# A change to a kernel

A Trainium2 kernel in raw Bass. Each change is traced through the code before it is run; then its result is given, and at the end why.

## The inputs

From the reference program:

~~~python
D_MODEL = 1024
BATCH = 1
SEQ = 512
DEPTH = 1
HEAD_DIM = 64
N_HEADS = D_MODEL // HEAD_DIM
N_HEADS_A = N_HEADS // 2
N_HEADS_B = N_HEADS - N_HEADS_A
DILATED_CONFIGS = ((128, 1), (512, 4), (2048, 16))
BLOCK = 128
KV_RANK = D_MODEL // 8
IDX_HEADS = 8
IDX_DIM = 64
IDX_SCALE = (IDX_HEADS * IDX_DIM) ** -0.5
TOPK_MAX = 256
D_FF = -(-8 * D_MODEL // (3 * 256)) * 256
EPS = 1e-6
SPLITS = (N_HEADS_A * HEAD_DIM, N_HEADS_A * HEAD_DIM, N_HEADS_A * HEAD_DIM,
          N_HEADS_B * HEAD_DIM, KV_RANK,
          IDX_HEADS * IDX_DIM, IDX_DIM, IDX_HEADS)
D_IN = sum(SPLITS)
D_MIX = 2 * D_MODEL
D_CONV = D_MIX // 2
D_LRU = D_MIX - D_CONV
CONV_GROUPS = 8
LRU_HEADS = 8
LRU_HEAD_DIM = D_LRU // LRU_HEADS
CONV_KERNEL = 31
SHORT_CONV = 4
LRU_C = 8.0
D_IN_2 = 3 * D_CONV + 2 * D_LRU
_drawn_inputs = setup_inputs
def setup_inputs(seed=0):
    out = dict(first_inputs(seed))
    for name, value in second_inputs(seed + 1).items():
        if name != "x":
            out[name + "_2"] = value
    return out
def setup_inputs(seed=0):
    import zlib
    import numpy as np
    out = dict(_drawn_inputs(seed))
    spreads = {}
    factors = {'b_ada': 3.321,
     'g_attn': 3.475,
     'kv_norm_g': 8.0,
     'g_ffn': 8.0,
     'dw_b_2': 6.475,
     'cln_g_2': 3.789,
     'cln_b_2': 8.0,
     'pw2_b_2': 7.011,
     'br_2': 46.048,
     'bi_2': 8.0}
    for name, (base, spread) in spreads.items():
        noise = np.random.default_rng([zlib.crc32(name.encode()), seed]).standard_normal(out[name].shape)
        drawn = base * np.exp(spread * noise) if base else spread * noise
        out[name] = __import__('jax').numpy.asarray(drawn.astype(out[name].dtype))
    for name, factor in factors.items():
        out[name] = (out[name] * factor).astype(out[name].dtype)
    return out
~~~

## The kernel

This version passes the check below. Parts that the changes do not touch are left out, as marked.

~~~python
from contextlib import ExitStack
import concourse.bass as bass
from concourse import mybir
F32 = mybir.dt.float32
F32R = mybir.dt.float32r
ALU = mybir.AluOpType
ACT = mybir.ActivationFunctionType
P = 128
T = 512
TT = T // P
D = 1024
KD = D // P
# ... lines 13 to 19 left out
NCOL = 256
CONV = 31
SHORT = 4
PADV, PADL = CONV - 1, SHORT - 1
# ... lines 24 to 26 left out
N_IN = len(W_IN_COLS)
C_OUT = N_IN
# ... lines 29 to 39 left out
ADA_PAIRS = ((0, 4), (1, 5), (2, 6), (3, 7))
# ... lines 41 to 85 left out
VECS = [("b_ada", 48), ("mod_b_2", 24), ("g_attn", 8), ("g_ffn", 8), ("g_final", 8), ("norm_g_2", 8),
        ("final_g_2", 8), ("cln_g_2", 8), ("cln_b_2", 8), ("pw2_b_2", 8), ("sc_b_2", 8), ("dw_b_2", 8),
        ("br_2", 8), ("bi_2", 8), ("lam_2", 8), ("sc_w_2", 32), ("pad", 48), ("dw_w_2", 248)]
VROW = {}
_at = 0
# ... lines 91 to 97 stand in the diff
        offset = [nc.sbuf_base + (-nc.sbuf_base) % 64]
        def fixed(name, shape, dt=F32, at=None):
            n = 4
            for s in shape[1:]:
                n *= s
            if at is None:
                at = offset[0]
                offset[0] += (n + 63) // 64 * 64
                assert offset[0] <= nc.sbuf_usable_end, (name, offset[0])
            return nc.alloc_sbuf_tensor_at(name, shape, dt, offset=at), at
        def sem(name):
            return ctx.enter_context(nc.semaphore(name))
        xT, _ = fixed("xT", [P, KD, T])
        act_hi, at_hi = fixed("act_hi", [P, KD, T], F32R)
        act_lo, at_lo = fixed("act_lo", [P, KD, T], F32R)
        w_stage = [fixed(f"w_stage{b}", [P, KD, NCOL])[0] for b in range(2)]
        w_hi = [fixed(f"w_hi{b}", [P, KD, NCOL], F32R)[0] for b in range(2)]
        w_lo = [fixed(f"w_lo{b}", [P, KD, NCOL], F32R)[0] for b in range(2)]
        tmp = [fixed(f"tmp{b}", [P, T])[0] for b in range(4)]
        rstd, _ = fixed("rstd", [P, T])
        ident, _ = fixed("ident_sb", [P, P])
        ones, _ = fixed("ones", [P, P])
        vcol, _ = fixed("vcol", [P, 512])
# ... lines 121 to 124 left out
        eps, _ = fixed("eps", [P, 1])
# ... lines 126 to 128 left out
        cols, _ = fixed("norm_columns", [P, 8, TT], at=at_negmax)
# ... lines 130 to 132 left out
        nothing, _ = fixed("nothing", [P, 8], at=at_expinv)
# ... lines 134 to 146 left out
        x_nat, _ = fixed("x_nat", [P, TT, D], at=at_qa)
# ... lines 148 to 171 left out
        x_sq, _ = fixed("x_squared", [P, TT, D], at=at_lo)
        ada_row = [ada_acc[o % 2][:, o // 2 % 2, :] for o in range(4)]
        wiT, _ = fixed("wiT", [P, T], at=at_comb[0])
        vrow, _ = fixed("vrow", [P, 4, P], at=at_wuv)
# ... lines 176 to 197 left out
        psum = ctx.enter_context(nc.psum_tensor("bank", [P, 8, 512], F32))
        bank = [psum[:, b, :] for b in range(8)]
# ... lines 200 to 208 left out
        s_vec = sem("vector_rows_loaded")
        s_x = [sem(f"x_loaded{t}") for t in range(TT)]
        s_late = sem("head_weights_loaded")
        s_lruw = sem("lru_weights_loaded")
        s_stage = [sem(f"w_stage_loaded{b}") for b in range(2)]
        s_hi = sem("w_hi_ready")
        s_lo = sem("w_lo_ready")
        s_wused = sem("w_used")
# ... lines 217 to 228 left out
        s_cact = sem("c_act_ready")
        s_vt = sem("vectors_turned")
        s_vcol = sem("vcol_ready")
        s_xt = sem("x_turned")
# ... lines 233 to 238 stand in the diff
        s_gsqused = sem("gained_squares_added")
        s_col = sem("column_sums_ready")
        s_mq = sem("second_mean_square_ready")
        s_diag = sem("diagonal_ready")
        s_diag1 = sem("second_diagonal_ready")
        s_spread = sem("rstd_spread")
# ... lines 245 to 251 left out
        s_acc = sem("in_acc_ready")
# ... lines 253 to 320 left out
        s_yclo = sem("yc_lo_ready")
        s_lam = sem("lam_step")
        s_lama = sem("lam_act")
        s_ot = sem("out_turned")
# ... lines 325 to 344 stand in the diff
            return (tmp + [rstd])[b][:].rearrange("p (s c) -> p s c", s=2)
        def ada_wait(engine, c):
            engine.wait_ge(s_ada[ADA_BUF[c]], 16 * ada_use(c))
        def w_cols(w, k0, kn, c0):
            return w.rearrange("(k p) c -> p k c", p=P)[:, k0:k0 + kn, bass.ds(c0, NCOL)]
        @block.sync
        def _(sp):
            def w_dma(n, src, half=None):
                b = n % 2 if half is None else half[0]
                if half is None:
                    if n >= 2:
                        sp.wait_ge(s_lo, n - 1)
                else:
                    sp.wait_ge(s_lo, n - 1)
                kn, cn = src.shape[1], src.shape[2]
                sp.dma_start(w_stage[b][:, 0:kn, 0:cn], src).then_inc(s_stage[b], 16)
            def ada_dma(c):
# ... lines 362 to 367 left out
                elif ADA_BUF[c] == 3:
                    sp.wait_ge(s_xt, KD)
                w, j = (a["w_ada"], c) if c < ADA1 else (a["mod_w_2"], c - ADA1)
                src = w.rearrange("(p t) c -> p t c", t=KD)[:, :, j * NCOL:(j + 1) * NCOL]
                sp.dma_start(ada_stage[c][:], src).then_inc(s_ada[ADA_BUF[c]], 16)
            sp.dma_start(c_sb[:, 0, :], a["c"].rearrange("o (p t) -> (o p) t", t=KD)).then_inc(s_c, 16)
            sp.dma_start(c_sb[:, 1, :], a["c_2"].rearrange("o (p t) -> (o p) t", t=KD)).then_inc(s_c, 16)
            sp.dma_start(ident[:], a["ident"]).then_inc(s_ident, 16)
            for t in range(TT):
                sp.dma_start(x_nat[:, t, :], a["x"][t * P:(t + 1) * P, :]).then_inc(s_x[t], 16)
# ... lines 378 to 397 left out
            for n in range(N_IN - 4):
                if ADA_FIRST + 4 + n < ADA_ATT:
                    ada_dma(ADA_FIRST + 4 + n)
                if n == 3:
                    sp.wait_ge(s_vt, 1)
# ... lines 403 to 419 left out
            with sp.Fori(2, KF // 2 + 2) as j:
# ... lines 421 to 423 left out
                sp.dma_start(ada2_stage[:], a["mod_w_2"].rearrange("(p t) c -> p t c", t=KD)[
                    :, :, bass.ds(j * NCOL + (ADA_LOOP - ADA1 - 2) * NCOL, NCOL)]).then_inc(s_adaloop, 16)
            def late_dma(b):
                c = ADA_LATE[b]
                w, j = (a["w_ada"], c) if c < ADA1 else (a["mod_w_2"], c - ADA1)
                sp.dma_start(late_stage[b][:], w.rearrange("(p t) c -> p t c", t=KD)[:, :, j * NCOL:(j + 1) * NCOL]).then_inc(
                    s_late_ada[b], 16)
            for n in range(12):
# ... lines 432 to 436 left out
                if n == 1:
                    sp.wait_ge(s_wused, C_DOWN)
# ... lines 439 to 453 left out
            for s in range(2 * TT):
                half, t = divmod(s, TT)
                cols = slice(half * D // 2, (half + 1) * D // 2)
                sp.wait_ge(s_on, s + 1)
                sp.dma_start(out[t * P:(t + 1) * P, cols], o_nat[:, t, cols]).then_inc(s_out, 16)
            sp.wait_ge(s_out, 16 * 2 * TT)
        @block.gpsimd
        def _(pool):
            def lo(n, b):
                pool.wait_ge(s_hi, n + 1)
                nc.gpsimd.tensor_tensor(w_lo[b][:], w_stage[b][:], w_hi[b][:].bitcast(F32),
                                        ALU.subtract).then_inc(s_lo, 1)
            slopes = [2.0 ** (-8.0 * (g + 1.0) / 16) for g in range(16)]
            def make_table(g):
# ... lines 468 to 475 left out
                m = nc.gpsimd.tensor_scalar(table[g % 4][:], dist[:], float(slopes[2 * h + kind]), 0.0, ALU.mult, ALU.add)
                if kind == 0:
                    m.then_inc(s_tabm, 1)
# ... lines 479 to 485 stand in the diff
                    make_table(0)
                    make_table(1)
                if n == C_OUT - 1:
# ... lines 489 to 492 left out
            for h in range(NH):
                make_table(NH + h)
                pool.wait_ge(s_tab, NH + h + 1)
                for i in range(TT):
# ... lines 497 to 502 left out
                    if i == 0:
                        nc.gpsimd.tensor_tensor(comb[s % 2][:, 0:n], t, causal[:, 0, :], ALU.add).then_inc(s_comb, 1)
                    else:
                        nc.gpsimd.tensor_tensor(comb[s % 2][:, 0:n], t, work[i][:], ALU.add).then_inc(s_comb, 1)
# ... lines 507 to 516 left out
            for p in range(KD // 2):
# ... lines 518 to 523 left out
                for k in (2 * p, 2 * p + 1):
                    pool.wait_ge(s_lhi, k + 1)
                    nc.gpsimd.tensor_tensor(lru_lo[:, k, 0:T], hidden[k % 2][:], lru_hi[:, k, :].bitcast(F32),
                                            ALU.subtract).then_inc(s_llo, 1)
# ... lines 528 to 531 left out
        def _(pe):
            def chunk_ready(n):
                pe.wait_ge(s_lo, n + 1)
            def normed_parts(j, k):
                pe.wait_ge(s_alo, KD * j + k + 1)
            def tile(dst, b, cols, n_k, rhs_hi, rhs_lo, first=True, last=True, wait=None, halfway=None):
# ... lines 538 to 547 left out
            def abreast(tiles, j, ks=range(KD)):
                for k in ks:
                    normed_parts(j, k)
                    for dst, b, cols, ready in tiles:
                        wh, wl = w_hi[b][:, k, cols], w_lo[b][:, k, cols]
                        pe.matmul(dst, wh, act_hi[:, k, :], start=(k == 0), stop=False)
                        pe.matmul(dst, wh, act_lo[:, k, :], start=False, stop=False)
                        mm = pe.matmul(dst, wl, act_hi[:, k, :], start=False, stop=(k == KD - 1))
                        if k == KD - 1:
                            mm.then_inc(ready, 1)
            def tile_tokens(dst, b, cols, t, wait=None):
# ... lines 559 to 582 left out
            def spread(more=None):
                pe.wait_ge(s_diag, TT * (norms[0] + 1))
                mm = pe.matmul(bank[4][:], ones[:], rstd[:], start=True, stop=True).then_inc(s_spread, 1)
                if more is not None:
                    pe.wait_ge(s_diag1, TT)
                    pe.matmul(bank[5][:], ones[:], more[:], start=True, stop=True).then_inc(s_spread1, 1)
# ... lines 589 to 606 left out
            def ada_rows(o):
# ... lines 608 to 611 left out
                for t in range(KD):
                    r = 32 * (t % 4)
                    mm = pe.matmul(bank[5 + o % 2][r:r + 1, 0:NCOL], c_act[:, 0, t:t + 1], ada_stage[c][:, t, :],
# ... lines 615 to 623 left out
            def ada_pair(j):
                ada_rows(2 * j)
                ada_rows(2 * j + 1)
                ada_turn(2 * j)
# ... lines 628 to 647 stand in the diff
            hi = lambda k: act_hi[:, k, :]
            lo = lambda k: act_lo[:, k, :]
            t_acc = [0]
            def acc_bank():
# ... lines 652 to 658 left out
            pairs = list(enumerate(PAIRS))
            def logits():
                if not pairs:
                    return
                p, (i, g) = pairs.pop(0)
# ... lines 664 to 671 left out
                for m in range(2):
                    half = slice(HD * m, HD * m + HD)
                    mm = pe.matmul(bank[logit_banks(p)[m]][:, 0:n], qiT[half, g, i * P:(i + 1) * P], kiT[half, 0:n],
                                   start=True, stop=True)
                mm.then_inc(s_lg, 1)
            ada_at = [ADA_FIRST]
            def ada_next(count):
                for _ in range(count):
# ... lines 680 to 686 stand in the diff
                    dst = [acc_bank()[:] for _ in range(4)]
# ... lines 688 to 695 stand in the diff
                    for tp in range(2):
                        dst = acc_bank()
                        for t in (2 * tp, 2 * tp + 1):
                            mm = tile_tokens(dst[:, (t % 2) * NCOL:(t % 2 + 1) * NCOL], b, slice(0, NCOL), t)
# ... lines 700 to 705 stand in the diff
                        if (n, m) == (2, 0):
                            pe.wait_ge(s_free, 4)
                            for t in range(TT):
                                mm = pe.transpose(bank[2][:, t * P:(t + 1) * P], ckvT[:, t * P:(t + 1) * P], ident[:])
                            mm.then_inc(s_ckvt, 1)
                        if (n, m) == (2, 1):
                            pe.wait_ge(s_free, 7)
                            for t in range(TT):
                                mm = pe.transpose(bank[3][:, t * 8:(t + 1) * 8], wiT[HD:HD + 8, t * P:(t + 1) * P],
                                                  ident[HD:HD + 8, HD:HD + 8])
# ... lines 716 to 792 left out
            def first_out(k):
# ... lines 794 to 796 left out
                b, cols = C_OUT % 2, slice(0, P)
# ... lines 798 to 857 left out
            for m2 in range(KD // 2):
                for g, (k0, kn) in enumerate(((0, 8), (8, 8), (16, 6))):
                    n = C_DOWN + 3 * m2 + g
                    pe.wait_ge(s_lo, n + 1)
                    for m in range(2):
# ... lines 863 to 865 left out
                        mm = tile(bank[t % 4][:], n % 2, slice(m * P, (m + 1) * P), kn,
                                  lambda k, k0=k0: ff_hi[:, k0 + k, :], lambda k, k0=k0: ff_lo[:, k0 + k, :],
                                  first=(g == 0), last=(g == 2))
# ... lines 869 to 882 left out
            with pe.Fori(1, KD // 2) as j:
                for q in range(2):
                    b = (C_IN2 + q) % 2
                    pe.wait_ge(s_lo, j * 2 + (C_IN2 + q + 1))
                    for m in range(2):
                        pe.wait_ge((s_sig, s_v)[q], j * 2 + (1 + m))
                        tile(bank[2 * q + m][:], b, slice(m * P, (m + 1) * P), KD, hi, lo).then_inc((s_i2acc, s_wused)[m], 1)
# ... lines 890 to 897 left out
            for slot in range(KD, C_LRU - C_IN2):
                n = C_IN2 + slot
                pe.wait_ge(s_lo, n + 1)
                for m in range(2):
# ... lines 902 to 906 left out
                    tile(bank[t % 4][:], n % 2, slice(m * P, (m + 1) * P), KD, hi, lo).then_inc((s_i2acc, s_wused)[m], 1)
# ... lines 908 to 910 left out
            def residual_tile(n0, t, rhs_hi, rhs_lo, free, ready):
                n = n0 + t // 2
                if t % 2 == 0:
                    pe.wait_ge(s_lo, n + 1)
                free(t)
                tile(bank[t % 4][:], n % 2, slice((t % 2) * P, (t % 2 + 1) * P), KD, rhs_hi, rhs_lo,
                     wait=ready if t == 0 else None).then_inc((s_racc, s_wused)[t % 2], 1)
# ... lines 918 to 920 left out
            for t in range(KD):
# ... lines 922 to 924 left out
                if t == MEAN_AFTER:
# ... lines 926 to 928 left out
                    pe.matmul(bank[5][:], ones[:], tmp[3][:], start=True, stop=True).then_inc(s_mean, 1)
# ... lines 930 to 934 left out
            with pe.Fori(0, 2) as j:
                for q in range(2):
                    b = (C_PW2 + q) % 2
                    pe.wait_ge(s_lo, j * 2 + (C_PW2 + q + 1))
                    for m in range(2):
                        pe.wait_ge(s_res, 3 * KD - 3 + 2 * q + m)
                        pe.wait_ge(s_yc, j * 4 + (2 * q + m + 1))
                        tile(bank[2 * q + m][:], b, slice(m * P, (m + 1) * P), KD,
                             lambda k: ln_hi[:, k, :], lambda k: ln_lo[:, k, :],
                             wait=(lambda k: pe.wait_ge(s_lnlo, k + 1)) if (q, m) == (0, 0) else None).then_inc((s_pacc, s_wused)[m], 1)
# ... lines 945 to 951 left out
            for s in range(2 * TT):
                half, t = divmod(s, TT)
# ... lines 954 to 957 left out
                for q in range(4):
                    k = 4 * half + q
                    mm = pe.transpose(bank[s % 4][:, q * P:(q + 1) * P], xT[:, k, t * P:(t + 1) * P], ident[:])
                mm.then_inc(s_ot, 1)
        @block.scalar
        def _(act):
            def hi_part(n, b, half):
                act.wait_ge(s_stage[b], half * 16 + 16)
# ... lines 966 to 987 stand in the diff
                j = norms[0]
                nc.scalar.activation(nothing[:, 4:5], eps[:, 0:1], ACT.Sqrt)
                for k in range(KD):
# ... lines 991 to 993 left out
                    nc.scalar.activation((tmp[k % 2] if k else rstd)[:], (src or xT)[:, k, :], ACT.Square).then_inc(s_sq, 1)
                    if gains:
                        if k >= 2:
                            act.wait_ge(s_gsqused, k - 1)
                        nc.scalar.activation(tmp[3 if k else 2][:], xT[:, k, :], ACT.Square, scale=col(gains, k)).then_inc(s_gsq, 1)
# ... lines 999 to 1001 left out
                nc.scalar.activation(cols[:, 0, :], bank[4][:, 0:TT], ACT.Sqrt, bias=eps[:, 0:1], scale=1.0 / D).then_inc(s_sd, 1)
                if gains:
                    act.wait_ge(s_mq, 1)
                    nc.scalar.activation(cols[:, 4, :], cols[:, 3, :], ACT.Sqrt, bias=eps[:, 0:1], scale=1.0 / D).then_inc(s_sd, 1)
# ... lines 1006 to 1015 left out
            for j in range(len(ADA_PAIRS)):
                for o in (2 * j, 2 * j + 1):
# ... lines 1018 to 1020 left out
                    nc.scalar.activation(ada_row[o % 4], bank[5 + o % 2][:, 0:NCOL], ACT.Copy).then_inc(s_rowsb, 1)
# ... lines 1022 to 1025 left out
            tiles = [0]
            firsts = [0]
            def arrived(n, last):
                if last:
                    act.wait_ge(s_wused, n + 1)
                else:
                    firsts[0] += 1
                    act.wait_ge(s_acc, firsts[0])
            def take(n, last, dst, src, scale=1.0):
                t = tiles[0]
                arrived(n, last)
                i = nc.scalar.activation(dst, src(bank[in_bank(t)]), ACT.Copy, scale=scale)
                tiles[0] += 1
                return i
            whole = lambda b: b[:]
            pairs = list(enumerate(PAIRS))
            def relus():
                if not pairs:
                    return
                p, (i, g) = pairs.pop(0)
                b, n = logit_banks(p)[0], P * (i + 1)
                act.wait_ge(s_lg, p + 1)
# ... lines 1048 to 1053 stand in the diff
                    take(n, False, qiT[:, 0, :], whole).then_inc(s_free, 1)
                    take(n, True, ckvT[:], whole).then_inc(s_free, 1)
                elif n == 2:
                    take(n, False, qiT[:, 3, :], whole).then_inc(s_free, 1)
                    act.wait_ge(s_ckvt, 1)
                    nc.scalar.activation(ckv[:].rearrange("p t r -> p (t r)"), bank[2][:], ACT.Copy).then_inc(s_ckvn, 1)
                    t = tiles[0]
                    arrived(n, True)
                    nc.scalar.activation(kiT[0:HD, :], bank[in_bank(t)][0:HD, :], ACT.Copy)
                    nc.scalar.activation(kiT[HD:P, :], bank[in_bank(t)][0:HD, :], ACT.Copy).then_inc(s_free, 1)
                    nc.scalar.activation(wiT[HD:HD + 8, :], bank[in_bank(t)][HD:HD + 8, :], ACT.Copy, scale=IDX_SCALE).then_inc(s_free, 1)
                    tiles[0] += 1
                    act.wait_ge(s_wiT, 1)
                    nc.scalar.activation(wi_sb[:].rearrange("p t h -> p (t h)"), bank[3][:, 0:TT * 8], ACT.Copy).then_inc(s_wi, 1)
                elif n >= 9:
                    if n == 9:
                        act.wait_ge(s_adaacc, ADA_ORD[ADA_ATT - 1] + 1)
                    for tp in range(2):
                        vs = slice((n - 9) * NCOL, (n - 8) * NCOL)
                        take(n, tp == 1, va[:, 2 * tp:2 * tp + 2, vs], lambda b: b[:].rearrange("p (t c) -> p t c", t=2)).then_inc(s_free, 1)
                else:
                    if n == 7:
                        act.wait_ge(s_adaacc, ADA_ORD[ADA_ATT - 1] + 1)
                    for m in range(2):
                        relus()
                        if n <= 4:
                            take(n, m == 1, qbT[:, 2 * (n - 3) + m, :], whole).then_inc(s_free, 1)
                        elif n <= 6:
                            take(n, m == 1, qaT[:, 2 * (n - 5) + m, :], whole, QSCALE).then_inc(s_free, 1)
# ... lines 1083 to 1089 stand in the diff
                if n == 6:
                    act.wait_ge(s_ckvt, 2)
                    nc.scalar.activation(ckvT[:], bank[4][:], ACT.Copy).then_inc(s_ckvT, 1)
            assert tiles[0] == N_IN_TILES
            def qlat_copy(h):
# ... lines 1095 to 1097 left out
                nc.scalar.activation(qlatT[h % 2][:], bank[2][:], ACT.Copy, scale=QSCALE).then_inc(s_qlT, 1)
# ... lines 1099 to 1104 left out
            def turned(v):
# ... lines 1106 to 1108 left out
                if kind == "A":
                    if v >= 2:
                        act.wait_ge(s_pv, through(v - 2))
                    nc.scalar.activation(pairT[v % 2][:, :, 0:i + 1, :].rearrange("p m k q -> p m (k q)"),
                                         psum[:, A_TURN[0]:A_TURN[1] + 1, 0:n], ACT.Copy).then_inc(s_pt, 2)
                else:
                    s = item(v)
                    act.wait_ge(s_pv, s - 2)
                    nc.scalar.activation(probsT[s % 3][:, 0:i + 1, :].rearrange("p k q -> p (k q)"),
                                         bank[B_TURN[s % 2]][:, 0:n], ACT.Copy).then_inc(s_pt, 1)
            qlat_copy(0)
            for tick in range(N_U + 10):
# ... lines 1121 to 1127 left out
                if 0 <= tick - 4 < N_A and UNITS[tick - 4][2] == TT - 1:
                    g = UNITS[tick - 4][1]
                    act.wait_ge(s_pv, through(tick - 4))
                    nc.scalar.activation(act_hi[:, g, :], bank[A_OUT[g % 2]][:], ACT.Copy).then_inc(s_mhi, 1)
                if N_A <= tick - 6 < N_U and UNITS[tick - 6][2] == TT - 1:
# ... lines 1133 to 1136 left out
                    nc.scalar.activation(olat[h % 2][:], bank[B_OUT[h % 2]][:], ACT.Copy).then_inc(s_oh, 1)
                if N_A <= tick - 9 < N_U and UNITS[tick - 9][2] == TT - 1:
# ... lines 1139 to 1141 left out
                    nc.scalar.activation(act_hi[half, 4 + h // 2, :], bank[3][half, :], ACT.Copy).then_inc(s_mhi, 1)
# ... lines 1143 to 1153 left out
            nc.scalar.activation(nothing[:, 4:5], eps[:, 0:1], ACT.Silu).then_inc(s_silu, 2)
            with act.Fori(0, KF // 2) as j:
                for q in range(2):
                    for m in range(2):
                        if q == 0:
                            act.wait_ge((s_guacc, s_wused)[m], j * 2 + (1, C_GU + 1)[m])
# ... lines 1160 to 1206 left out
            def lru_mult(p):
                for k in (2 * p, 2 * p + 1):
                    act.wait_ge(s_m, k + 1)
                    nc.scalar.activation(l_pad[:, k, 0:T], l_pad[:, k, 0:T], ACT.Sqrt).then_inc(s_mt, 1)
            def lru_high(p):
                for k in (2 * p, 2 * p + 1):
                    act.wait_ge(s_y, k + 1)
                    nc.scalar.activation(lru_hi[:, k, :], hidden[k % 2][:], ACT.Copy).then_inc(s_lhi, 1)
            act.wait_ge(s_lam, LAM_STEPS)
            for slot in range(KD, C_LRU - C_IN2):
                n = C_IN2 + slot
                dst, func, lead = ((l_pad, ACT.Copy, PADL), (lgate, ACT.Silu, 0), (cgate, ACT.Silu, 0))[(slot - KD) // 4]
                for m in range(2):
                    act.wait_ge(*((s_wused, n + 1) if m else (s_i2acc, slot + 1)))
# ... lines 1221 to 1236 left out
            nc.scalar.activation(tmp[2][:], bank[5][:], ACT.Copy, scale=1.0 / D).then_inc(s_mu, 1)
# ... lines 1238 to 1257 left out
            for s in range(2 * TT):
                half, t = divmod(s, TT)
                act.wait_ge(s_ot, s + 1)
                nc.scalar.activation(o_nat[:, t, half * 512:(half + 1) * 512], bank[s % 4][:], ACT.Copy).then_inc(s_on, 1)
        @block.vector
        def _(dve):
            V = nc.vector
            dve.memset(eps[:], EPS).then_inc(s_set, 1)
            dve.memset(ones[:], 1.0).then_inc(s_set, 1)
            dve.memset(fourths[:], 0.0).then_inc(s_set, 1)
            dve.wait_ge(s_set, 3)
            for r in range(0, P, 32):
                dve.memset(fourths[r:r + 1, :], 1.0).then_inc(s_set, 1)
# ... lines 1271 to 1276 stand in the diff
                late = ADA_LATE.index(c) if c in ADA_LATE else None
                acc = late_acc(late) if late is not None else ada_acc[ADA_ACC[o]]
                if t == 0:
                    if late is None:
# ... lines 1281 to 1284 left out
                src, w = (ada_stage[c] if late is None else late_stage[late])[:, t, :], c_act[:, 0 if c < ADA1 else 1, t:t + 1]
                part = bank[6][:, (t % 2) * NCOL:(t % 2 + 1) * NCOL]
# ... lines 1287 to 1290 left out
                if t < 2:
                    i = V.tensor_scalar(part, src, w, None, ALU.mult)
# ... lines 1293 to 1299 left out
            def add_squares(k, gained=False):
# ... lines 1301 to 1306 left out
                V.tensor_tensor(rstd[:], rstd[:], tmp[k % 2][:], ALU.add).then_inc(s_sqused, 1)
                if gained:
# ... lines 1309 to 1311 left out
                    V.tensor_tensor(tmp[2][:], tmp[2][:], tmp[3][:], ALU.add).then_inc(s_gsqused, 1)
# ... lines 1313 to 1317 left out
            def diagonal(dst, c, ready):
                for t in range(TT):
                    V.tensor_scalar(dst[:, t * P:(t + 1) * P], ident[:], cols[:, c, t:t + 1], None, ALU.mult).then_inc(ready, 1)
# ... lines 1321 to 1326 left out
            def rstd_columns_2():
# ... lines 1328 to 1331 left out
                V.tensor_tensor(cols[:, 3, :], cols[:, 2, :], bank[4][:, TT:2 * TT], ALU.mult).then_inc(s_mq, 1)
# ... lines 1333 to 1339 left out
            def normed(slot, shift, rstd):
                j = splits[0]
                splits[0] += 1
                for k in range(KD + 1):
                    if k < KD:
                        if k >= 2:
                            dve.wait_ge(s_alo, KD * j + k - 1)
                        V.scalar_tensor_tensor(tmp[k % 2][:], xT[:, k, :], scale1[:, slot, k:k + 1], rstd[:],
                                               ALU.mult, ALU.mult).then_inc(s_u, 1)
                    if k >= 1:
                        dve.wait_ge(s_ahi, KD * j + k)
                        V.scalar_tensor_tensor(act_lo[:, k - 1, :], tmp[(k - 1) % 2][:], modc(shift + k - 1),
                                               act_hi[:, k - 1, :].bitcast(F32), ALU.add, ALU.subtract).then_inc(s_alo, 1)
            sds[0] += 1
            dve.wait_ge(s_sd, sds[0])
            link(V.reciprocal(cols[:, 1, :], cols[:, 0, :]))
            dve.wait_ge(s_ident, 16)
# ... lines 1357 to 1368 stand in the diff
                V.scalar_tensor_tensor(scale1[:, slot, :], mod[:, sc:sc + KD], 1.0,
                                       vcol[:, VROW[gain]:VROW[gain] + KD], ALU.add, ALU.mult).then_inc(s_mod, 1)
            halves = lambda t, j: t[:, 0:2 * KD].rearrange("p (s k) -> p s k", s=2)[:, :, 2 * j:2 * j + 2]
            dve.wait_ge(s_spread, 1)
            dve.wait_ge(s_xTr, KD // 2)
            dve.wait_ge(s_xTo, KD // 2)
            splits[0] += 1
            for j in range(len(ADA_PAIRS)):
                ks = slice(2 * j, 2 * j + 2)
                dve.wait_ge(s_rowmm, 2 * j + 2)
                V.tensor_tensor(halves(mod, j), halves(bank[7], j), halves(vcol, j), ALU.add).then_inc(s_mod1, 1)
                dve.wait_ge(s_mod1, 2 * j + 1)
                V.scalar_tensor_tensor(scale1[:, 0, ks], mod[:, SC1 + 2 * j:SC1 + 2 * j + 2], 1.0,
                                       vcol[:, VROW["g_attn"] + 2 * j:VROW["g_attn"] + 2 * j + 2], ALU.add, ALU.mult).then_inc(s_mod1, 1)
                dve.wait_ge(s_mod1, 2 * j + 2)
                for k in (2 * j, 2 * j + 1):
                    if k >= 2:
                        dve.wait_ge(s_alo, k - 1)
                    V.scalar_tensor_tensor(tmp[k % 2][:], xT[:, k, :], scale1[:, 0, k:k + 1], bank[4][:],
                                           ALU.mult, ALU.mult).then_inc(s_u, 1)
                for k in (2 * j, 2 * j + 1):
# ... lines 1390 to 1395 stand in the diff
            def ada_more(count, chunks):
                for _ in range(count):
                    c, t = divmod(ada_done[0], ADA_ITEMS)
# ... lines 1399 to 1401 left out
            def score_sum(p, m):
                i, g = PAIRS[p]
                h, n, s = 2 * g + m, P * (i + 1), 2 * p + m
                src, w = bank[logit_banks(p)[m]][:, 0:n], wi_sb[:, i, h:h + 1]
                dve.wait_ge(s_relu, p + 1)
                if h == 0:
                    V.tensor_scalar(score[i][:], src, w, None, ALU.mult).then_inc(s_score, 1)
                else:
                    dve.wait_ge(s_score, s)
                    V.scalar_tensor_tensor(score[i][:], src, w, score[i][:], ALU.mult, ALU.add).then_inc(s_score, 1)
# ... lines 1412 to 1414 left out
            for t in range(TT):
                V.tensor_tensor_reduce(tmp[2][:, t * P:(t + 1) * P], ckv[:, t, :], ckv[:, t, :], 1.0, 0.0,
                                       ALU.mult, ALU.add, ckv_ss[:, 0, t:t + 1]).then_inc(s_ckv, 1)
# ... lines 1418 to 1456 left out
            V.tensor_tensor(mod[:, 16:2 * ADA_ATT], bank[7][:, 16:2 * ADA_ATT], vcol[:, 16:2 * ADA_ATT], ALU.add).then_inc(s_mod, 1)
            def least(s, n, t):
# ... lines 1459 to 1461 left out
                V.tensor_tensor_reduce(tmp[s % 2][:, 0:n], least_bank(s)[:, 0:n], t, 1.0, 3.0e38,
                                       ALU.add, ALU.min, negmax[:, s:s + 1]).then_inc(s_min, 1)
# ... lines 1464 to 1505 left out
            def residual(n0, gain, groups=1, gained=False, turn=0, between=0, chunks=()):
                r0 = added[0]
# ... lines 1508 to 1534 left out
            with dve.Fori(0, KF // 2) as j:
                dve.wait_ge(s_adaloop, j * 16 + 16)
                dve.wait_ge(s_adamm, j + ADA_DVE)
                for t in range(KD):
                    src, w = ada2_stage[:, t, :], c_act[:, 1, t:t + 1]
# ... lines 1540 to 1609 left out
            def convolve(count):
                for _ in range(min(count, len(taps) - taps_done[0])):
                    k, tap = taps[taps_done[0]]
                    src, w = v_pad[:, k, tap:tap + T], col("dw_w_2", 8 * tap + k)
# ... lines 1614 to 1630 left out
            def short_conv(p):
                for tap in range(SHORT):
                    for k in (2 * p, 2 * p + 1):
                        src = l_pad[:, k, tap:tap + T]
# ... lines 1635 to 1679 left out
            for k in range(KD):
                V.tensor_tensor(conv[:, k, :], conv[:, k, :], tmp[2][:], ALU.subtract).then_inc(s_cen, 1)
# ... lines 1682 to 1688 left out
            dve.wait_ge(s_spread, 4)
            t = VAR_AFTER + 1
            for k in range(KD + 1):
# ... lines 1692 to 1695 left out
                if k >= 1:
# ... lines 1697 to 1699 left out
                    V.tensor_tensor(ln_lo[:, k - 1, :], tmp[2 + (k - 1) % 2][:], ln_hi[:, k - 1, :].bitcast(F32), ALU.subtract).then_inc(s_lnlo, 1)
# ... lines 1701 to 1705 left out
            V.memset(nothing[:, 2:3], 0.0).then_inc(s_yc, 4)
            for k in range(KD):
                dve.wait_ge(*((s_wused, C_PW2 + k // 2 + 1) if k % 2 else (s_pacc, k // 2 + 1)))
                if k >= 2:
                    dve.wait_ge(s_yclo, k - 1)
                V.scalar_tensor_tensor(tmp[k % 2][:], bank[k % 4][:], col("pw2_b_2", k), cgate[:, k, :], ALU.add, ALU.mult).then_inc(s_yc, 1)
# ... lines 1712 to 1714 left out
                V.tensor_tensor(act_lo[:, k, :], tmp[k % 2][:], act_hi[:, k, :].bitcast(F32), ALU.subtract).then_inc(s_yclo, 1)
# ... lines 1716 to 1722 left out
            dve.wait_ge(s_spread, 5)
            for k in range(KD):
                V.scalar_tensor_tensor(xT[:, k, :], xT[:, k, :], col("final_g_2", k), bank[4][:], ALU.mult, ALU.mult).then_inc(s_xf, 1)
# ... lines 1726 to 1736 left out
def kernel(**inputs):
# ... lines 1738 to 1741 left out
    p, x = np.arange(P)[:, None], np.arange(T)[None, :]
    d = p + (T - P) - x
    held = ((d >= 0) & (d <= 128)).astype(int) + ((d >= 0) & (d % 4 == 0)) + ((d >= 0) & (d % 16 == 0))
    key = np.arange(P)[None, :]
    tables = {
        "dist": d.astype(np.float32),
        "maskA": np.where(held > 0, -np.log(np.maximum(held, 1)), BIG).astype(np.float32),
        "causal": np.stack([np.where(key > p, BIG, 0.0), np.where(key > p, -3.0e38, 3.0e38)], 1).astype(np.float32),
        "ident": np.eye(P, dtype=np.float32),
    }
    arrays, aps = {}, {}
    for name in _INS:
        v = np.ascontiguousarray(inputs[name])
        if v.ndim >= 3:
            v = v.reshape(v.shape[1:])
        elif name not in ("c", "c_2", "kv_norm_g"):
            v = v.reshape(-1)
# ... lines 1759 to 1764 stand in the diff
    out = nc.dram_tensor("out_0", (T, D), F32, kind="ExternalOutput").ap()
    build(nc, aps, out)
    r = run_bass_kernel_spmd(nc, [arrays], core_ids=[0])
    return r.results[0]["out_0"].reshape(_OUT)
~~~

## The check

Each version is built for the chip and then run in the instruction-level simulator with its race detector on. The run must end, and the outputs must be finite and agree with the reference within bounds. A version can fail by a data race, a semaphore race, a deadlock, NaN or inf, wrong values, a read of memory that it has not written, or a refusal by the build. The simulator fills memory that was never written with NaN and refuses most reads of bytes that still belong to an earlier tile.

## Change 1, to the kernel above

~~~diff
--- before.py
+++ after.py
@@ -91,7 +91,7 @@
 for _name, _n in VECS:
     VROW[_name] = _at
     _at += _n
-NVEC_DMAS = len(VECS) - 1 + 1
+X_BANK = (0, 1, 2, 3, 4, 7, 0, 1)
 SETS = 8
 def build(nc, a, out):
     with ExitStack() as ctx:
@@ -233,6 +233,9 @@
         s_xTr = sem("xT_ready")
         s_xTo = sem("xT_odd_ready")
         s_xsq = sem("x_squared")
+        s_xsqo = sem("x_odd_squared")
+        s_halfhi = sem("half_w_hi_ready")
+        s_halflo = sem("half_w_lo_ready")
         s_sq = sem("squares_ready")
         s_sqused = sem("squares_used")
         s_gsq = sem("gained_squares_ready")
@@ -325,20 +328,6 @@
         s_on = sem("out_copied")
         s_out = sem("out_stored")
         block = ctx.enter_context(nc.Block())
-        def vec_parts():
-            parts = []
-            for name, n in VECS:
-                if name == "pad":
-                    continue
-                src = a[name].rearrange("(r c) -> r c", c=P)
-                r0, done = VROW[name], 0
-                while done < n:
-                    tile, row = divmod(r0 + done, P)
-                    m = min(n - done, P - row)
-                    parts.append((vrow[row:row + m, tile, :], src[done:done + m, :]))
-                    done += m
-            assert len(parts) == NVEC_DMAS
-            return parts
         def ada_use(c):
             return ADA_BUF[:c + 1].count(ADA_BUF[c])
         def late_acc(b):
@@ -479,7 +468,9 @@
                     pool.wait_ge(s_tabm, h + 1)
                     m = nc.gpsimd.tensor_tensor(table[g % 4][:], table[g % 4][:], maskA[:], ALU.add)
                 m.then_inc(s_tab, 1)
-            for n in range(2, C_OUT + 2):
+            for n in (0, *range(3, C_OUT + 2)):
+                if n == 3:
+                    pool.wait_ge(s_lo, 3)
                 lo(n, n % 2)
                 if n == 5:
                     pool.wait_ge(s_const, 16 * NCONST)
@@ -628,20 +619,27 @@
                 ada_turn(2 * j + 1)
             pe.wait_ge(s_set, SETS)
             pe.wait_ge(s_ident, 16)
-            for t in range(TT):
-                pe.wait_ge(s_x[t], 16)
-            for k in range(KD):
-                if k >= 4:
-                    pe.wait_ge(s_xTr if k % 2 == 0 else s_xTo, (k - 4) // 2 + 1)
-                for t in range(TT):
-                    mm = pe.transpose(bank[k % 4][:, t * P:(t + 1) * P], x_nat[:, t, k * P:(k + 1) * P], ident[:])
-                mm.then_inc(s_xt, 1)
-            pe.wait_ge(s_diag, TT)
-            pe.matmul(bank[4][:], ones[:], rstd[:], start=True, stop=True).then_inc(s_spread, 1)
-            pe.wait_ge(s_vec, 16 * NVEC_DMAS)
+            pe.wait_ge(s_vec, 16)
             for q, rows in enumerate(VROWS):
                 mm = pe.transpose(bank[6][:, q * P:q * P + rows], vrow[0:rows, q, :], ident[0:rows, 0:rows])
             mm.then_inc(s_vt, 1)
+            def x_turn(k, t):
+                return pe.transpose(bank[X_BANK[k]][:, t * P:(t + 1) * P], x_nat[:, t, k * P:(k + 1) * P], ident[:])
+            for t in range(TT):
+                pe.wait_ge(s_x[t], 16)
+                for k in range(6):
+                    mm = x_turn(k, t)
+                    if t == TT - 1:
+                        mm.then_inc(s_xt, 1)
+            for k in (6, 7):
+                pe.wait_ge(s_xTr if k % 2 == 0 else s_xTo, 1)
+                for t in range(TT):
+                    mm = x_turn(k, t)
+                mm.then_inc(s_xt, 1)
+            pe.wait_ge(s_xTr, 3)
+            pe.wait_ge(s_diag, TT)
+            pe.matmul(bank[4][:], ones[:], rstd[:], start=True, stop=True).then_inc(s_spread, 1)
+            pe.wait_ge(s_xTo, 3)
             pe.wait_ge(s_vcol, 3)
             pe.wait_ge(s_cact, 1)
             ada_pair(0)
@@ -680,7 +678,10 @@
                     ada_products(ada_at[0])
                     ada_at[0] += 1
             for n in range(N_IN):
-                chunk_ready(n)
+                if n == 2:
+                    pe.wait_ge(s_halflo, 1)
+                else:
+                    chunk_ready(n)
                 b = n % 2
                 if n == 0:
                     chunk_ready(1)
@@ -688,8 +689,10 @@
                     for j in range(len(ADA_PAIRS)):
                         if j + 1 < len(ADA_PAIRS):
                             ada_pair(j + 1)
-                        abreast([(dst[0], 0, slice(0, P), s_acc), (dst[1], 0, slice(P, 2 * P), s_wused),
-                                 (dst[2], 1, slice(P, 2 * P), s_acc), (dst[3], 1, slice(0, P), s_wused)], 0, (2 * j, 2 * j + 1))
+                        first = [(dst[0], 0, slice(0, P), s_acc), (dst[1], 0, slice(P, 2 * P), s_wused)]
+                        second = [(dst[2], 1, slice(P, 2 * P), s_acc), (dst[3], 1, slice(0, P), s_wused)]
+                        for tiles in ((first + second,) if j + 1 < len(ADA_PAIRS) else (first, second)):
+                            abreast(tiles, 0, (2 * j, 2 * j + 1))
                 elif n == 1:
                     pass
                 elif n >= 9:
@@ -700,6 +703,8 @@
                         mm.then_inc((s_acc, s_wused)[tp], 1)
                 else:
                     for m in range(2):
+                        if (n, m) == (2, 1):
+                            chunk_ready(n)
                         tile(acc_bank()[:], b, slice(m * P, (m + 1) * P), KD, hi, lo,
                              halfway=logits if n >= 3 else None).then_inc((s_acc, s_wused)[m], 1)
                         ada_next(ADA_AFTER.get(t_acc[0] - 1, 0))
@@ -966,22 +971,23 @@
                 if not isinstance(n, int) or n >= 2:
                     act.wait_ge(s_wused, n - 1)
                 nc.scalar.activation(w_hi[b][:], w_stage[b][:], ACT.Copy).then_inc(s_hi, 1)
+            nc.scalar.dma_start(vrow[:], a["vecs"].rearrange("(q r) c -> r q c", r=P)).then_inc(s_vec, 16)
             act.wait_ge(s_c, 32)
             nc.scalar.activation(c_act[:], c_sb[:], ACT.Silu).then_inc(s_cact, 1)
-            for n, (dst, src) in enumerate(vec_parts()):
-                nc.scalar.dma_start(dst, src).then_inc(s_vec, 16)
             act.wait_ge(s_set, SETS)
-            for t in range(TT):
+            nc.scalar.activation(nothing[:, 4:5], eps[:, 0:1], ACT.Sqrt)
+            act.wait_ge(s_vt, 1)
+            nc.scalar.activation(vcol[:, 0:208], bank[6][:, 0:208], ACT.Copy).then_inc(s_vcol, 1)
+            nc.scalar.activation(vcol[:, 256:504], bank[6][:, 256:504], ACT.Copy).then_inc(s_vcol, 1)
+            for t in range(0, TT, 2):
                 act.wait_ge(s_x[t], 16)
                 nc.scalar.activation(x_sq[:, t, :], x_nat[:, t, :], ACT.Square, accum_out=cols[:, 7, t:t + 1]).then_inc(s_xsq, 1)
-            act.wait_ge(s_xsq, TT)
+            act.wait_ge(s_xsq, TT // 2)
+            act.wait_ge(s_xsqo, TT // 2)
             nc.scalar.activation(cols[:, 0, :], cols[:, 7, :], ACT.Sqrt, bias=eps[:, 0:1], scale=1.0 / D).then_inc(s_sd, 1)
             for k in range(0, KD, 2):
                 act.wait_ge(s_xt, k + 1)
-                nc.scalar.activation(xT[:, k, :], bank[k % 4][:], ACT.Copy).then_inc(s_xTr, 1)
-            act.wait_ge(s_vt, 1)
-            nc.scalar.activation(vcol[:, 0:208], bank[6][:, 0:208], ACT.Copy).then_inc(s_vcol, 1)
-            nc.scalar.activation(vcol[:, 256:504], bank[6][:, 256:504], ACT.Copy).then_inc(s_vcol, 1)
+                nc.scalar.activation(xT[:, k, :], bank[X_BANK[k]][:], ACT.Copy).then_inc(s_xTr, 1)
             norms = [0]
             def squares(ready, src=None, gains=None, between=None):
                 norms[0] += 1
@@ -1048,6 +1054,10 @@
                 nc.scalar.activation(psum[:, b:b + 2, 0:n], psum[:, b:b + 2, 0:n], ACT.Relu).then_inc(s_relu, 1)
             for n in range(N_IN):
                 if n == 0:
+                    act.wait_ge(s_stage[0], 32)
+                    act.wait_ge(s_wused, 1)
+                    nc.scalar.activation(w_hi[0][:, :, 0:P], w_stage[0][:, :, 0:P], ACT.Copy).then_inc(s_halfhi, 1)
+                    nc.scalar.activation(w_hi[0][:, :, P:NCOL], w_stage[0][:, :, P:NCOL], ACT.Copy).then_inc(s_hi, 1)
                     take(n, False, qiT[:, 1, :], whole).then_inc(s_free, 1)
                     take(n, True, qiT[:, 2, :], whole).then_inc(s_free, 1)
                 elif n == 1:
@@ -1083,7 +1093,8 @@
                         else:
                             take(n, m == 1, kaT[:, 2 * (n - 7) + m, :], whole).then_inc(s_free, 1)
                         relus()
-                hi_part(n + 2, n % 2, (n + 2) // 2)
+                if n:
+                    hi_part(n + 2, n % 2, (n + 2) // 2)
                 if n == 4:
                     act.wait_ge(s_ckv, TT)
                     nc.scalar.activation(ckv_ss[:, 1, :], ckv_ss[:, 0, :], ACT.Sqrt, bias=eps[:, 0:1], scale=1.0 / P).then_inc(s_ckvsd, 1)
@@ -1271,6 +1282,12 @@
             dve.memset(bank[5][:, 0:NCOL], 0.0).then_inc(s_set, 1)
             assert SETS == 8
             dve.wait_ge(s_set, SETS)
+            dve.wait_ge(s_vcol, 2)
+            dve.memset(bank[6][:, 0:NCOL], 0.0).then_inc(s_vcol, 1)
+            for t in range(1, TT, 2):
+                dve.wait_ge(s_x[t], 16)
+                V.tensor_tensor_reduce(x_sq[:, t, :], x_nat[:, t, :], x_nat[:, t, :], 1.0, 0.0,
+                                       ALU.mult, ALU.add, cols[:, 7, t:t + 1]).then_inc(s_xsqo, 1)
             steps = [0]
             def ada_step(c, t):
                 o = ADA_ORD[c]
@@ -1357,12 +1374,10 @@
             diagonal(rstd, 1, s_diag)
             for k in range(1, KD, 2):
                 dve.wait_ge(s_xt, k + 1)
-                V.tensor_copy(xT[:, k, :], bank[k % 4][:]).then_inc(s_xTo, 1)
-            for n in range(2):
-                dve.wait_ge(s_hi, n + 1)
-                V.tensor_tensor(w_lo[n][:], w_stage[n][:], w_hi[n][:].bitcast(F32), ALU.subtract).then_inc(s_lo, 1)
-            dve.wait_ge(s_vcol, 2)
-            V.memset(bank[6][:, 0:NCOL], 0.0).then_inc(s_vcol, 1)
+                V.tensor_copy(xT[:, k, :], bank[X_BANK[k]][:]).then_inc(s_xTo, 1)
+            dve.wait_ge(s_hi, 2)
+            dve.wait_ge(s_lo, 1)
+            V.tensor_tensor(w_lo[1][:], w_stage[1][:], w_hi[1][:].bitcast(F32), ALU.subtract).then_inc(s_lo, 1)
             nm = [0]
             def fold(gain, sc, slot):
                 nm[0] += 1
@@ -1390,6 +1405,11 @@
                     dve.wait_ge(s_ahi, k + 1)
                     V.scalar_tensor_tensor(act_lo[:, k, :], tmp[k % 2][:], modc(SH1 + k),
                                            act_hi[:, k, :].bitcast(F32), ALU.add, ALU.subtract).then_inc(s_alo, 1)
+            dve.wait_ge(s_halfhi, 1)
+            V.tensor_tensor(w_lo[0][:, :, 0:P], w_stage[0][:, :, 0:P], w_hi[0][:, :, 0:P].bitcast(F32), ALU.subtract).then_inc(s_halflo, 1)
+            dve.wait_ge(s_hi, 3)
+            V.tensor_tensor(w_lo[0][:, :, P:NCOL], w_stage[0][:, :, P:NCOL], w_hi[0][:, :, P:NCOL].bitcast(F32),
+                            ALU.subtract).then_inc(s_lo, 1)
             nm[0] += 1
             V.memset(nothing[:, 5:6], 0.0).then_inc(s_mod, 2)
             ada_done = [0]
@@ -1759,6 +1779,11 @@
         if name == "dw_w_2" or name == "sc_w_2":
             v = v.reshape(-1)
         tables[name] = v
+    vecs = np.zeros((512, P), np.float32)
+    for name, n in VECS:
+        if name != "pad":
+            vecs[VROW[name]:VROW[name] + n] = tables.pop(name).reshape(n, P)
+    tables["vecs"] = vecs
     for name, v in tables.items():
         arrays[f"in_{name}"] = v
         aps[name] = nc.dram_tensor(f"in_{name}", v.shape, F32, kind="ExternalInput").ap()
~~~

### Trace

1. Hunks in order.
- `NVEC_DMAS` goes, `X_BANK = (0, 1, 2, 3, 4, 7, 0, 1)` comes.
- New semaphores are `s_xsqo`, `s_halfhi`, `s_halflo`; `vec_parts` goes.
- Pool computes `lo(0)`, skips chunks 1 and 2, and waits `s_lo` 3 before chunk 3.
- PE turns the vectors into bank 6 first, then x over banks 0-4 and 7, then spreads.
- PE at n=2 waits `s_halflo`, with `chunk_ready(2)` moved to m=1; the last `abreast` pair is split in two.
- ACT issues one `vrow` DMA, copies `vcol` early, squares t=0,2, and makes `w_hi[0]` of chunk 2 in halves.
- DVE clears bank 6 early, squares t=1,3, makes `w_lo[1]`, and later both halves of `w_lo[0]` for chunk 2.
- The host packs `vecs`.

2. Do the packed rows match? The counts are 48+24 = 72, thirteen vectors of 8 give 176, `sc_w_2` 208, pad 256, `dw_w_2` 504. `vecs` has 512 rows. `"(q r) c -> r q c"` with r=128 gives [128, 4, 128], the shape of `vrow`. Row R goes to partition R%128 and tile R//128, as the removed `divmod` did. Pad rows are zeros. `s_vec` gets a single 16, and PE waits 16. The pop happens after `tables[name] = v` for every input; other printed uses of the popped names as DRAM inputs are absent. This agrees.

3. Bank 6: PE transposes write it after `s_set` 8 and `s_vec`. ACT reads it after `s_vt` 1 and adds 1 and 2 to `s_vcol`. DVE clears it after `dve.wait_ge(s_vcol, 2)` and adds the third. PE reaches `ada_pair(0)` only after `pe.wait_ge(s_vcol, 3)`. There is one writer per step and no bank is shared in time.

4. Is there a cycle at the start? DVE waits `s_vcol` 2, which needs ACT past `s_c`, `s_set`, `s_vt`. `s_vt` needs PE with `s_set`, `s_ident`, `s_vec`. The eighth `s_set` increment comes from DVE before its `s_vcol` wait. ACT then waits `s_xsqo` 2, which DVE gives after `s_x[1]`, `s_x[3]`; DVE waits for `s_sd` only later. The chain has no loop.

5. Squares. ACT writes `x_sq` t=0,2 and columns 0,2 of `cols[:, 7, :]`; DVE writes t=1,3 and columns 1,3. ACT reads all four after `s_xsq` 2 and `s_xsqo` 2. Both inputs of `tensor_tensor_reduce` are the same SBUF slice, so their start quadrants agree, and the same form is used for `ckv`. `x_sq` lies on `act_lo`: DVE first writes `act_lo` after `s_sd`, which follows both waits. The write is ordered.

6. Who overwrites `x_nat`? SP's buffer 3 waits `s_xt` of KD. Could DVE still be reading x? `s_xt` reaches 7 only after PE passes `s_xTr` 1, an ACT copy placed after `act.wait_ge(s_xsqo, TT // 2)`. So both DVE reads have finished, and PE has finished its own reads at 8.

7. X transposes: t=0..2 write k=0..5 into banks 0,1,2,3,4,7 without increments; t=3 adds `s_xt` 1..6 in order. ACT reads k=0 from bank 0 after 1, k=4 from bank 4 after 5. DVE reads k=1 after 2, k=5 from bank 7 after 6. k=6 reuses bank 0 after `s_xTr` 1, and k=7 reuses bank 1 after `s_xTo` 1. The next transposes in the same bank clear only bits; the Trainium skill's PSUM page says `first_mm` clears bits and not data, so columns t=0 survive t=1.

8. Reuse of banks 4 and 7. Spreading into bank 4 stands behind `pe.wait_ge(s_xTr, 3)`, meaning k=0,2,4 copied. The `ada` turn into bank 7 stands behind `pe.wait_ge(s_xTo, 3)`, meaning k=1,3,5 copied. `ada_turn`'s body is left out, so its start flags cannot be read. For the first input tiles, k=6,7 sit in banks 0,1; `normed_parts` needs `s_alo`, and DVE passed `s_xTr` 4 and its own fourth `s_xTo` before that.

9. Can PE and DVE block each other here? PE for k=7 needs `s_xTo` 1, which needs `s_sd`, the diagonal and `s_xt` 2. PE gave `s_xt` 2 already. `s_diag` comes from DVE before those copies. It drains.

10. Chunks 0 and 1. Pool: `s_hi` 1, writes `w_lo[0]`, `s_lo`=1. DVE: `s_hi` 2 and `s_lo` 1, writes `w_lo[1]`, `s_lo`=2. PE waits 1 then 2. SP's load of chunk 2 waits `s_lo` 1, and only Pool can give that, after ACT's read of `w_stage[0]` too.

11. Split pair j=3. `first` runs k=6,7 for dst0 and dst1, `s_acc`=1 and `s_wused`=1; `second` runs the same for dst2 and dst3, giving 2 and 2. At `s_wused` 1 every read of `w_hi[0]` and `w_lo[0]` is over, since matmuls complete in program order and later ones use buffer 1. k=0 with start=True occurs only in j=0, so no sum restarts.

12. Chunk 2. ACT: `s_stage[0]` 32 and `s_wused` 1, the same numbers `hi_part(2, 0, 1)` would use. It writes columns 0:128 with `s_halfhi`, then 128:256 with `s_hi`=3. DVE reads 0:128 after `s_halfhi` while ACT writes 128:256: the bytes are disjoint. DVE's write of `w_lo[0]` is behind `s_wused` 1 through ACT. `s_halflo` admits PE's m=0 on 0:128; m=1 has `chunk_ready(2)`, `s_lo` 3.

13. Does anything loop now that ACT delays its two takes? ACT waits for the stage load and PE's dst1; dst1 needs `s_alo` 8, which DVE issues before `dve.wait_ge(s_halfhi, 1)`. The stage load needs `s_lo` 1. SP's lines around chunk 2 are left out. PE's `s_free` 4 at (2,0) comes after ACT's n=0 and n=1 takes, which need only dst0..dst3.

14. Later counts. ACT's `hi_part(3)` at n=1 gives `s_hi` 4. Pool waits `s_lo` 3, then `s_hi` 4, then `s_lo`=4. SP's chunk 4 waits `s_lo` 3, DVE's second half; the first half went earlier down the same strict FIFO. ACT's `hi_part(4)` waits `s_wused` 3, after PE passed `s_lo` 3. Pool cannot take the third increment, so no `s_lo` wait is ambiguous.

15. The early `ACT.Sqrt` on `nothing[:, 4:5]` reads `eps` after `s_set` 8, and no printed line reads that column.

16. Weighing: no fault follows from printed lines. The riskiest access is the half-chunk `w_hi[0]`/`w_lo[0]` rewrite beside PE's use, closed by `act.wait_ge(s_wused, 1)`. The remaining doubt is in the hidden `ada_turn` and SP lines. The forecast is that the version should pass.

Verdict before the run: it passes the check (chance of passing: 84 in 100).

### Result

The version passed the check. It also gave the right result on a Trainium2 chip.

## Why change 1 passed

A near version failed with a semaphore race:

~~~text
SemaphoreRace: Pool (I-512) increments semaphore 113:w_lo_ready from 3 to 4 and is not ordered after PE (I-1038)'s wait for it >= 3, which can be met by DVE (I-6153) (incremented it to 3) and also by this update: on hardware the wait may pass after either.
~~~

From that version to this one:

~~~diff
--- before.py
+++ after.py
@@ -470,4 +470,6 @@
                 m.then_inc(s_tab, 1)
             for n in (0, *range(3, C_OUT + 2)):
+                if n == 3:
+                    pool.wait_ge(s_lo, 3)
                 lo(n, n % 2)
                 if n == 5:
~~~

The weak place is the count on `s_lo`, because DVE and Pool both add to it. DVE gives the third increment, for columns P to NCOL of chunk 2, after `dve.wait_ge(s_hi, 3)`. Pool gives the fourth, for chunk 3.

Inside `lo(3, 1)` Pool waits only for `s_hi` 4. ACT reaches that in `hi_part(3, ...)` at n=1, and nothing there requires DVE to have finished its second half. Without the added line, Pool's increment could arrive before DVE's. PE's `chunk_ready(2)`, a wait for `s_lo` 3, could then pass before columns P to NCOL of `w_lo[0]` are written.

The near version's message says this: Pool's update "from 3 to 4" is not ordered after PE's wait for >= 3, which DVE's update or Pool's can meet. In that simulated run DVE did come first; the missing order is the fault.

`if n == 3: pool.wait_ge(s_lo, 3)` closes it. The first three increments are Pool's for chunk 0 and DVE's two, so 3 cannot be reached without DVE's second half. The rule comes from the message: a wait must not be satisfiable by a different, unordered increment. For chunk 4, `hi_part` waits `s_wused` 3, which PE gives after its own wait for `s_lo` 3.

The trace in hindsight. The forecast was right. Step 14 decided it: Pool waits for `s_lo` 3, then `s_hi` 4, and only then makes `s_lo` 4, so Pool cannot supply the third increment. Recounted, the values are Pool 1, DVE 2, DVE 3, Pool 4. Steps 10 and 12 supply the earlier counts. Step 16 named the half-chunk rewrite of `w_hi[0]` and `w_lo[0]` as the riskiest access, not the shared count, although that count guards the second half of the same rewrite.

Step 8 left `ada_turn`'s start flags open, and step 13 left SP's lines around chunk 2 open. The simulator pass and the correct chip result show no failure from either; other chip schedules were not run.

To carry over. When part of a chain of increments on one semaphore moves to another engine, list who gives each value, and check, wherever an engine waits for value n, that the increment to n+1 is ordered after that wait or after the increments that it counted.
